# A change to a kernel

A Trainium2 kernel in Tile. Each change is traced through the code before it is run; then its result is given, and at the end why.

## The inputs

From the reference program:

~~~python
D_MODEL = 1024
BATCH = 1
SEQ = 2048
DEPTH = 1
GRID_W = 64
MIX_WIDTH = 2 * D_MODEL
HG_WIDTH = MIX_WIDTH // 2
HG_HEAD_DIM = 128
HG_HEADS = HG_WIDTH // HG_HEAD_DIM
HG_CHUNK = 32
NA_WIDTH = MIX_WIDTH - HG_WIDTH
NA_HEAD_DIM = 64
NA_HEADS = NA_WIDTH // NA_HEAD_DIM
NA_ROWS_MAX = 8
NA_KC = 16
NA_SPAN = 2 * NA_KC
IN_COLS = 5 * HG_WIDTH + 4 * NA_WIDTH
ADA_COLS = 3 * D_MODEL
DEEPNORM_ALPHA = (2 * DEPTH) ** 0.25
DEEPNORM_BETA = (8 * DEPTH) ** -0.25
LN_EPS = 1e-5
RMS_EPS = 1e-6
kernel_name = "hymba_hgrn2_natten_deepnorm_encoder"
_drawn_inputs = setup_inputs
def setup_inputs(seed: int = 0) -> dict:
    key = jax.random.key(seed)
    ks = jax.random.split(key, 12)
    f32 = jnp.float32
    x = jax.random.normal(ks[0], (BATCH, SEQ, D_MODEL), f32)
    c = jax.random.normal(ks[1], (BATCH, D_MODEL), f32)
    ada_w = jax.random.normal(ks[2], (DEPTH, D_MODEL, ADA_COLS), f32) * D_MODEL ** -0.5
    ada_b = jax.random.normal(ks[3], (DEPTH, ADA_COLS), f32) * 0.02
    w_in = jax.random.normal(ks[4], (DEPTH, D_MODEL, IN_COLS), f32) * D_MODEL ** -0.5
    lb_logits = jax.random.normal(ks[5], (2, DEPTH, HG_WIDTH), f32)
    hg_norm_g = 1.0 + 0.02 * jax.random.normal(ks[6], (DEPTH, HG_HEAD_DIM), f32)
    rpb = jax.random.normal(ks[7], (DEPTH, NA_HEADS, 2 * NA_ROWS_MAX - 1, 2 * NA_KC - 1), f32) * 0.1
    w_out = jax.random.normal(ks[8], (DEPTH, MIX_WIDTH, D_MODEL), f32) * (MIX_WIDTH ** -0.5 * DEEPNORM_BETA)
    ln_g = 1.0 + 0.02 * jax.random.normal(ks[9], (DEPTH, D_MODEL), f32)
    ln_b = 0.02 * jax.random.normal(ks[10], (DEPTH, D_MODEL), f32)
    return {"x": x, "c": c, "ada_w": ada_w, "ada_b": ada_b, "w_in": w_in, "lb_logits": lb_logits,
            "hg_norm_g": hg_norm_g, "rpb": rpb, "w_out": w_out, "ln_g": ln_g, "ln_b": ln_b}
def setup_inputs(seed=0):
    import zlib
    import numpy as np
    out = dict(_drawn_inputs(seed))
    spreads = {}
    factors = {'ada_b': 4.584, 'hg_norm_g': 68.912, 'rpb': 62.222, 'ln_g': 22.032, 'ln_b': 23.242}
    for name, (base, spread) in spreads.items():
        noise = np.random.default_rng([zlib.crc32(name.encode()), seed]).standard_normal(out[name].shape)
        drawn = base * np.exp(spread * noise) if base else spread * noise
        out[name] = __import__('jax').numpy.asarray(drawn.astype(out[name].dtype))
    for name, factor in factors.items():
        out[name] = (out[name] * factor).astype(out[name].dtype)
    return out
~~~

## The kernel

This version passes the check below. Parts that the changes do not touch are left out, as marked.

~~~python
import math
from contextlib import ExitStack, contextmanager, nullcontext
from itertools import chain
import concourse.bass as bass
import concourse.tile as tile
from concourse import mybir
from concourse.masks import make_identity
from concourse._compat import with_exitstack
F32 = mybir.dt.float32
F32R = mybir.dt.float32r
U32 = mybir.dt.uint32
AF = mybir.ActivationFunctionType
ALU = mybir.AluOpType
PSUM = bass.MemoryType.PSUM
D = 1024
SEQ = 2048
P = 128
KT = D // P
HALF = 1024
GRP = 512
# ... lines 21 to 26 left out
LN_EPS = 1e-5
PRI = 1500
RMS_EPS = 1e-6
KS = (0, 8, 24, 32)
WR = 4
@with_exitstack
def body(ctx: ExitStack, tc: tile.TileContext, t):
    nc = tc.nc
    dve, act, pool, pe = nc.vector, nc.scalar, nc.gpsimd, nc.tensor
    dma = nc.sync.dma_start
    x, out = t["x"], t["out"]
    cp = ctx.enter_context(tc.tile_pool(name="cp", bufs=1))
    pp = ctx.enter_context(tc.tile_pool(name="pp", bufs=2, space=PSUM))
    main = ctx.enter_context(ExitStack())
    hp = main.enter_context(tc.tile_pool(name="hp", bufs=1))
    wp = main.enter_context(tc.tile_pool(name="wp", bufs=2))
    sh = main.enter_context(tc.tile_pool(name="sh", bufs=2))
    cur = {}
    @contextmanager
    def psum_phase(name, psb, pmap={}):
        with tc.tile_pool(name="p" + name, bufs=1, space=PSUM, reuse_waits="tile") as q:
            cur.update(psum=q, ps=psb, map=pmap)
            yield
    @contextmanager
    def phase(name, bufs, smap={}):
        with tc.tile_pool(name=name, bufs=1, reuse_waits="tile") as p:
            cur.update(pool=p, bufs=bufs, smap=smap)
            yield
    def dram(name, shape, dt=F32):
        if name in t:
            return t[name]
        return nc.dram_tensor(name, shape, dt, kind="Internal").ap()
# ... lines 59 to 61 left out
    c_d = dram("c_d", (D,))
# ... lines 63 to 68 left out
    nv_d = [dram(f"nv{i}", (SEQ, 256)) for i in range(4)]
# ... lines 70 to 78 left out
    def nm(s):
        cnt[0] += 1
        return f"{s}_{cnt[0]}"
    def tl(tag, dt=F32, shape=None):
        if tag in cur["smap"]:
            tag = cur["smap"][tag]
            return sh.tile([P, 512], dt, tag=tag, name=nm(tag), bufs=SH[tag])
        return cur["pool"].tile([P, 512] if shape is None else shape, dt, tag=tag, name=nm(tag), bufs=cur["bufs"].get(tag, 1))
    def short(dt=F32):
        return tl("s", dt)
    def ps(tag="mx"):
        if tag == "pj":
            return pp.tile([P, 512], F32, tag=tag, name=nm("pj"))
        tag = cur["map"].get(tag, tag)
        return cur["psum"].tile([P, 512], F32, tag=tag, name=nm("ps"), bufs=cur["ps"][tag])
    act.preload_act_table_set("natural_log_exp_and_others")
    ident = cp.tile([P, P], F32, name="ident")
    make_identity(nc, ident)
    ones = cp.tile([P, P], F32R, name="ones")
    pool.memset(ones.bitcast(F32), 1.0)
    eps_ln = cp.tile([P, 1], F32, name="eps_ln")
    pool.memset(eps_ln, LN_EPS)
# ... lines 101 to 136 stand in the diff
            mod["h"] = [short(), short()]
            for i in range(2):
                dma(mod["h"][i], c_d[i * 512:(i + 1) * 512].rearrange("(o n) -> o n", o=1).to_broadcast([P, 512]))
        mod[m] = [tl("x"), tl("x")]
        for i in range(2):
            dma(mod[m][i], t["ada_w"][16 + m][:, i * 512:(i + 1) * 512])
    def gate_sum(m):
        at = adab[:, 16 + m:17 + m]
        for i, dst in enumerate((gsum[:, m:m + 1], gatec[:, m:m + 1])):
            w = mod[m][i]
            pinned(dve.tensor_tensor_reduce(w, w, mod["h"][i], scale=1.0, scalar=at, op0=ALU.mult, op1=ALU.add, accum_out=dst))
            at = dst
        if m == KT - 1:
            dma(gate_d.rearrange("m p -> p m"), gatec)
    def rstd_of(dst, var):
        n = dst.shape[1]
        v = cp.tile([P, n], F32, tag=f"rs_v{n}", name=nm("v"), bufs=2)
        dve.tensor_scalar(v, var, 1.0, LN_EPS, op0=ALU.mult, op1=ALU.add)
        l = cp.tile([P, n], F32, tag=f"rs_l{n}", name=nm("l"), bufs=2)
        act.activation(l, v, AF.Ln)
        act.activation(dst, l, AF.Exp, scale=-0.5)
        dve.tensor_mul(l, dst, dst)
        dve.tensor_mul(l, l, v)
        dve.tensor_scalar(l, l, -0.5, 1.5, op0=ALU.mult, op1=ALU.add)
        dve.tensor_mul(dst, dst, l)
    def x_load(g, pre=None):
        xs = []
        for i in range(4):
            xt = [pre if pre and i == 0 else tl("x"), tl("x")]
            r0 = g * GRP + i * P
            for a in range(2):
                dma(xt[a], x[r0:r0 + P, a * 512:(a + 1) * 512])
            xs.append(xt)
        return xs
    def x_stats(xs, pin=lambda x: x):
        mv = cp.tile([P, 4, 2], F32, tag="xmv", name=nm("xmv"), bufs=2)
        for i in range(4):
            x_stat(xs[i], mv[:, i, :], pin)
        return x_rate(mv)
    def x_stat(xt, mv, pin=lambda x: x):
        st = cp.tile([P, 2, 6], F32, tag="bnst", name=nm("bnst"), bufs=4)
        for a in range(2):
            pin(dve.bn_stats(st[:, a, :], xt[a]))
        dve.bn_aggr(mv, st)
    def x_rate(mv):
        r = cp.tile([P, 4], F32, tag="xr", name=nm("xr"), bufs=2)
        rstd_of(r, mv[:, :, 1])
        b = cp.tile([P, 4], F32, tag="xb", name=nm("xb"), bufs=2)
        dve.scalar_tensor_tensor(b, mv[:, :, 0], -1.0, r, op0=ALU.mult, op1=ALU.mult)
        return mv, r, b
    def x_scale(xs, how, a, on_act=2):
        mv, r, b = how
        for i in range(4):
            if i < on_act:
                act.activation(xs[i][a], xs[i][a], AF.Identity, scale=r[:, i:i + 1], bias=b[:, i:i + 1])
            else:
                dve.tensor_scalar(xs[i][a], xs[i][a], mv[:, i, 0:1], r[:, i:i + 1], op0=ALU.subtract, op1=ALU.mult)
    def h_piece(xs, k, hi, lo, early=False):
        pt = ps("hx")
        for i in range(4):
            pe.transpose(pt[:, i * P:(i + 1) * P], xs[i][k // 4][:, (k % 4) * P:(k % 4 + 1) * P], ident)
        tmp = short()
        act.activation(tmp, pt, AF.Identity, scale=scale1[:, k:k + 1], bias=shift[:, k:k + 1])
        if early:
            act.activation(hi, tmp, AF.Copy)
            return lambda: dve.tensor_tensor(lo, tmp, hi, op=ALU.subtract)
        dve.tensor_copy(hi, tmp)
        dve.tensor_tensor(lo, tmp, hi, op=ALU.subtract)
    hts = {}
    def h_alloc():
        for g in range(2):
            for k in range(KT):
                for s in range(2):
                    hts[g, k, s] = hp.tile([P, GRP], F32R, tag=f"h{g}_{k}_{s}", name=nm("h"))
    def load_split(src, nb, alloc=None, pri=PRI, raws=None):
        his, los = [], []
        with tc.high_priority(offset=pri):
            for i in range(nb):
                raw = raws() if raws else wp.tile([P, 512], F32, tag="wraw", name=nm("wr"), bufs=WR)
                dma(raw, src(i))
                if alloc:
                    hi, lo = alloc("wh"), alloc("wl")
                else:
                    hi = wp.tile([P, 512], F32R, tag="whi", name=nm("wh"), bufs=4)
                    lo = wp.tile([P, 512], F32R, tag="wlo", name=nm("wl"), bufs=4)
                act.activation(hi, raw, AF.Copy)
                dve.tensor_tensor(lo, raw, hi, op=ALU.subtract)
                his.append(hi)
                los.append(lo)
        return his, los
    def proj_mm(pz, his, los, g, k):
        wh = his[k // 4][:, (k % 4) * P:(k % 4 + 1) * P]
# ... lines 229 to 237 stand in the diff
                for tp in range(2):
                    for i in range(2):
                        g, o = divmod(((t2 * 2 + tp) * 2 + i) * P, GRP)
                        hh, hl = (hts[g, k, s][:, o:o + P] for s in range(2))
                        for n, (a, b) in enumerate(((hh, wh), (hh, wl), (hl, wh))):
                            pe.matmul(pzs[tp][:, i * 256:(i + 1) * 256], a, b, start=(k == 0 and n == 0 and i == 0), stop=(k == KT - 1 and n == 2), skip_group_check=True)
                if k % 2:
                    if k == KT - 1:
                        for tp, pz in enumerate(pzs):
                            v = tl("vo")
                            with tc.high_priority(offset=PRI):
                                act.activation(v, pz, AF.Copy)
                                r0 = half * HALF + (t2 * 2 + tp) * 256
# ... lines 251 to 257 stand in the diff
    def lower_bounds():
        pinned(dve.tensor_tensor(lbt, lg, lg, op=ALU.subtract))
        act.activation(lbt, lbt, AF.Exp)
        dve.reciprocal(lg, lbt)
        dve.tensor_mul(lbt, lbt, lg)
        dve.tensor_tensor(lbt, lbt, lbt, op=ALU.subtract)
        dve.tensor_scalar(l1m, lbt, -1.0, 1.0, op0=ALU.mult, op1=ALU.add)
        act.activation(l1m, l1m, AF.Ln)
    normg = cp.tile([P, 1], F32, name="normg")
    sfb, pdb, pd_i, msk = [], [], [0], {}
    def hgrn_init():
        p = cur["pool"]
        msk["mskd"] = p.tile([P, 3, 32], F32, tag="mskd", name="mskd")
        dma(msk["mskd"], t["mskd"])
        for i in range(2):
            b = p.tile([P, 2 * P], F32, tag=f"pdb{i}", name=f"pdb{i}")
# ... lines 274 to 277 left out
    def sigmoid(e):
        dve.tensor_scalar_min(e, e, ECAP)
        act.activation(e, e, AF.Ln, bias=1.0)
        act.activation(e, e, AF.Exp, scale=-1.0)
    def rms_out(u, g, o_sb, sg, tok, lag=1):
        sq = tl("t")
        act.activation(sq, o_sb, AF.Square)
# ... lines 285 to 287 left out
        dve.tensor_tensor(sl_, sq, sh_, op=ALU.subtract)
        for _ in range(lag):
            yield
        pss = ps("ss")
        pe.matmul(pss, ones, sh_, start=True, stop=False)
        pe.matmul(pss, ones, sl_, start=False, stop=True)
        r = tl("t")
        act.activation(r, pss, AF.Ln, scale=1.0 / 128.0, bias=eps_rms)
        act.activation(r, r, AF.Exp, scale=-0.5)
        dve.tensor_mul(r, r, o_sb)
        yv = tl("t")
        dve.tensor_tensor(yv, r, sg, op=ALU.mult)
# ... lines 300 to 303 left out
    KUS = 0.68
    def hgrn_dense(u, half, bygroup=False, reload=None, feed=None):
        st = {"e": {}, "q": {}, "v": {}, "sg": {}}
        def out(n, g, pz):
# ... lines 308 to 322 left out
            else:
                with tc.high_priority(offset=PRI):
                    gt = tl("gt")
# ... lines 326 to 329 left out
                sg = tl("sg")
                dve.tensor_tensor(sg, gt, r, op=ALU.mult)
                st["sg"][g] = sg
        for gs in ((0,), (1,)) if bygroup else ((0, 1),):
            for n, c0 in HCOL:
                wv = t["w_in"][(c0 + u * P) // P]
                his, los = feed.take(2) if feed else load_split(lambda i: wv[:, i * 512:(i + 1) * 512], 2)
                for g in gs:
                    pz = ps("pj")
# ... lines 339 to 350 left out
    HTOT = 2 * len(HCOL) * KT * KUS
# ... lines 352 to 492 left out
            po = ps("po")
# ... lines 494 to 542 left out
        for _ in tail:
# ... lines 544 to 546 left out
    def hgrn_tail(u, half, sgs, ubs, decs, qibs, os_, decb_all):
        R = None
# ... lines 549 to 554 left out
        for g in (1, 0):
            po = os_[g]
            pend = []
            for b in range(3, -1, -1):
# ... lines 559 to 568 left out
                R = rn
# ... lines 570 to 593 left out
                po = ps("pc")
# ... lines 595 to 600 left out
        rows = tint.rearrange("a j q r h k -> (a j q) (r h k)").rearrange("(x y) m -> y x m", y=P)
        src = bigt.rearrange("p (o m) -> p o m", o=1).to_broadcast([P, 3, 448])
        pinned(dma(rows[:, :, 0:448], src))
        pinned(dma(rows[:, :, 960:1408], src))
    def bias_rows():
        rp = cp.tile([120, 62], F32, name="rp")
        for hh in range(2):
            src = t["rpb"][0, hh * 15, 0:1]
            pinned(dma(rp[:, hh * 31:hh * 31 + 31], bass.AP(src.tensor, src.offset, [[930, 8], [31, 15], [1, 31]])))
        return rp
    def bias_tables(rp):
        nbt = tl("nb", shape=[P, 3072])
        pool.memset(nbt, BIG)
        def put(j, i0, i1, kc0, dk, s0, ds):
            n = i1 - i0
            o = j * 1024 + i0 * 64 + kc0
            dst = bass.AP(nbt.tensor, nbt[:, o:o + 1].offset, [[nbt.ap[0][0], 120], [64 + dk, n], [32, 2], [1, 16]])
            src = bass.AP(rp.tensor, rp[:, s0:s0 + 1].offset, [list(rp.ap[0]), [ds, n], [31, 2], [1, 16]])
            pinned(dve.tensor_scalar(dst, src, 8.0, None, op0=ALU.mult))
        put(0, 0, 9, 0, 0, 15, -1)
        put(0, 9, 16, 1, 1, 7, 0)
        put(1, 0, 16, 0, 1, 7, 0)
        put(2, 0, 8, 8, 1, 7, 0)
        put(2, 8, 16, 16, 0, 7, -1)
        pinned(dma(nb_d, nbt[0:120]))
    def bias_pair(p):
        src = nb_d[p * 15:(p + 1) * 15].rearrange("r (q m) -> r q m", m=64)
# ... lines 628 to 649 left out
        src, to = nv_d[p2][half * HALF + KS[j], 0:1], nw_d[p2][j, half * (HALF // 2), 0:1]
        paced(dma(flat(to, to.offset, (32 * 256, 16), (1, 32 * 256)), flat(src, src.offset, (GW * 256, 16), (1, 32 * 256))))
    def expand():
        for _ in range(8):
# ... lines 654 to 681 left out
    NCOL = (("q", 5120), ("k", 6144), ("g", 8192))
    NCOL0 = (("k", 6144), ("q", 5120), ("g", 8192))
    def evac(pt):
        raw = tl("raw")
        with tc.high_priority(offset=PRI):
            act.activation(raw, pt, AF.Copy)
        return raw
    class Feed:
# ... lines 690 to 697 left out
                        raw = wp.tile([P, 512], F32, tag="wraw", name=nm("wr"), bufs=WR)
                        dma(raw, wv[:, i * 512:(i + 1) * 512])
                        self.raws[-1].append(raw)
        def split(self, n):
            self.load(n)
            while len(self.tiles) < min(n, len(self.cts)):
                self.tiles.append(([], []))
                for raw in self.raws[len(self.tiles) - 1]:
                    hi = wp.tile([P, 512], F32R, tag="whi", name=nm("wh"), bufs=4)
                    lo = wp.tile([P, 512], F32R, tag="wlo", name=nm("wl"), bufs=4)
                    tc.keep_in_program_order(act.activation(hi, raw, AF.Copy))
                    dve.tensor_tensor(lo, raw, hi, op=ALU.subtract)
                    for x, y in zip(self.tiles[-1], (hi, lo)):
                        x.append(y)
    class Chunks:
        def __init__(self, srcs):
            self.srcs, self.raws, self.tiles, self.taken, self.due = srcs, [], [], 0, []
            self.load(WR)
        def load(self, n):
            while len(self.raws) < min(n, len(self.srcs)):
                with tc.high_priority(offset=PRI):
                    raw = wp.tile([P, 512], F32, tag="wraw", name=nm("wr"), bufs=WR)
                    dma(raw, self.srcs[len(self.raws)])
                    self.raws.append(raw)
        def split(self):
            n = len(self.tiles)
            if n == len(self.srcs):
                return
            raw = self.raws[n]
            hi = wp.tile([P, 512], F32R, tag="whi", name=nm("wh"), bufs=4)
            lo = wp.tile([P, 512], F32R, tag="wlo", name=nm("wl"), bufs=4)
            pinned(act.activation(hi, raw, AF.Copy))
            dve.tensor_tensor(lo, raw, hi, op=ALU.subtract)
            self.tiles.append((hi, lo))
            self.load(n + 1 + WR)
        def free(self, lag=2):
            self.due.append(lag)
        def tick(self):
            self.due = [n - 1 for n in self.due]
            while self.due and self.due[0] <= 0:
                self.due.pop(0)
                self.split()
        def take(self, n):
            self.taken += n
            return Part(self, self.taken - n, 0), Part(self, self.taken - n, 1)
    class Part:
        def __init__(self, feed, at, s):
            self.feed, self.at, self.s = feed, at, s
# ... lines 746 to 752 stand in the diff
            r += [t["w_in"][c // P + u][:, i * 512:(i + 1) * 512] for _, c in NCOL0 for i in range(2)]
        return r + [t["w_in"][c // P][:, i * 512:(i + 1) * 512] for _, c in HCOL for i in range(2)]
    def first_stream(st, feed):
        if st.p % 2 == 0:
            for _ in vproj(t["w_v"][st.p // 2], nv_d[st.p // 2], 0, feed):
                feed.tick()
                yield 2.9
        todo = []
        for n, c in NCOL0:
            his, los = feed.take(2)
            for g in range(2):
                pz = ps("pj")
                for k in range(KT):
                    proj_mm(pz, his, los, g, k)
                    if k == KT - 1:
                        st.raws[n][g] = evac(pz)
                        todo = [(n, g)]
                    if g == 1 and k % 4 == 3:
                        feed.free()
                    feed.tick()
                    if k == 1 and todo:
                        st.piece(*todo.pop())
                    yield KUS
        st.piece(*todo.pop())
    def natten_stream(p, half, feed=None, bygroup=False):
        raws = {n: [None, None] for n, _ in NCOL}
        def gen():
            for gs in ((0,), (1,)) if bygroup else ((0, 1),):
                for n, c in NCOL:
                    if feed:
# ... lines 783 to 786 left out
                        his, los = feed.tiles[i]
                    else:
                        wv = t["w_in"][(c + p * P) // P]
                        his, los = load_split(lambda i: wv[:, i * 512:(i + 1) * 512], 2)
                    for g in gs:
                        pz = ps("pj")
# ... lines 793 to 800 left out
    NLEN = 2 * len(NCOL) * KT * KUS
    VLEN = 8 * 2.9
# ... lines 803 to 808 left out
    KBASE = (0, 4)
    KPIECE = (((0, 8, 0, 0), (8, 12, 1, 0)), ((0, 8, "k0", 0), (8, 12, "k1", 0), (12, 16, 0, 0), (16, 20, 0, 256), (20, 28, 1, 0)))
    keysets = []
    mirrors = []
    class Prep:
# ... lines 814 to 821 left out
        def src(self, n, R):
# ... lines 823 to 870 left out
        def piece(self, n, g):
            if n == "k":
                self.k(g)
                dma(nk_d[self.p][:, 256:768] if g else nk_d[self.p][:, 0:256], self.raws[n][g] if g else self.raws[n][g][:, 256:512])
            elif g:
                dma({"q": nq_d, "g": ng_d}[n][self.p], self.raws[n][g])
            elif n == "q":
                self.q(0)
            else:
                self.gate(0)
# ... lines 881 to 885 left out
    class Natten:
# ... lines 887 to 900 left out
                scs = [ps("sc"), ps("sc")]
# ... lines 902 to 941 left out
        def turned(self, R, ss):
            nch = (TILE[R][1] * 32 + P - 1) // P
            pts = []
            for hh, s in enumerate(ss):
                ptp = ps("pt")
                for c in range(nch):
                    pe.transpose(ptp[:, c * P:(c + 1) * P], s[:, c * P:(c + 1) * P], ident)
                pt = tl("pt")
# ... lines 950 to 958 left out
                self.po[R] = ps("po")
# ... lines 960 to 986 left out
    def natten_woven(st, nxt, pipe, extra=None, finish=False):
# ... lines 988 to 996 left out
        if st.half == 0:
            for i in (0, 2):
# ... lines 999 to 1005 left out
                yield 2
                tasks(i + 1)
            if finish:
                sums(pipe, 0)
                yield 1
            return
        for i in range(0, len(n.order), 2):
            R, js = n.order[i][0], [j for _, j in n.order[i:i + 2]]
            soft = n.scores(R, js)
            pipe.append([n, R, js[0], soft[0]()])
            sums(pipe, 3)
            yield 1
            turn(pipe, 3)
            pipe.append([n, R, js[1], soft[1]()])
            yield 2
            tasks(i)
            turn(pipe, 3)
            yield 1
            tasks(i + 1)
    def turn(pipe, n):
        if len(pipe) >= n:
            m, r, c, ss = pipe[-n]
            pipe[-n][3] = m.turned(r, ss)
    def sums(pipe, keep):
        while len(pipe) > keep:
            m, r, c, pts = pipe.pop(0)
            m.sums(r, c, pts)
    SH = {"e": 8, "q": 4, "vt": 4, "gt": 2, "sg": 4, "bk": 4}
    HPS = ({"tr": 1, "pu": 1, "pa": 1, "pb": 1, "po": 2}, {"ss": "po", "pc": "po"})
    SPS = ({"sc": 2, "pt": 2, "po": 2}, {"hx": "pt"})
# ... lines 1036 to 1042 stand in the diff
    SM0 = {"raw": "e", "Q": "q", "sg": "sg", "e": "e", "q": "q", "vo": "vt", "gt": "gt"}
# ... lines 1044 to 1133 stand in the diff
                st.piece(n, g)
        for _ in range(2):
            feed.free(0)
# ... lines 1137 to 1143 stand in the diff
        pipe, xs = [], {}
        def rows(g):
            xs[g] = x_load(2 + g)
        how = {}
        def stats(g):
            how[g] = x_stats(xs[g], pinned)
        def scale(g, a):
            x_scale(xs[g], how[g], a)
        def piece(g, k):
            a, b = short(F32R), short(F32R)
            h_piece(xs[g], k, a, b)
            dma(hs[k][:, 0, g * GRP:(g + 1) * GRP], a.bitcast(F32))
            dma(hs[k][:, 1, g * GRP:(g + 1) * GRP], b.bitcast(F32))
        slots = {i: [] for i in range(32)}
        slots[0].append((bias_pair, 1))
        for m in range(8):
# ... lines 1160 to 1162 left out
        for g, i in ((0, 10), (1, 21)):
            slots[i].append((rows, g))
            slots[i + 1].append((stats, g))
            slots[i + 2].append((scale, g, 0))
            slots[i + 3].append((scale, g, 1))
            for k in range(KT):
                slots[i + 3 + k].append((piece, g, k))
        for u in range(2, 8):
            slots[4 * u - 6].append((bias_pair, u))
        for w in range(8):
            extra = {i: slots[4 * w + i] for i in range(4)}
            if w < 7:
                nxt = Prep(w + 1, 0, {n: [None, None] for n, _ in NCOL})
                dense, total, steps = first_stream(nxt, feed), NLEN + (0 if w % 2 == 0 else VLEN), 8
            else:
                nxt, dense, total, steps = None, hgrn_dense(0, 0, feed=feed), HTOT, 9
# ... lines 1179 to 1181 left out
    def border_dense(dense):
# ... lines 1183 to 1187 left out
        yield from vstream(1)
# ... lines 1189 to 1195 left out
    def weave(mix, dense, total, steps, last=0, lead=0.0):
        got, done, cum = [], [0.0], 0.0
        def upto(x):
            while done[0] < x and not got:
                try:
                    done[0] += next(dense)
                except StopIteration as e:
                    got.append(e.value)
        share = HTOT / total if last else 1.0
        upto(lead)
        while True:
            try:
                cum += next(mix)
            except StopIteration as e:
                tail = e.value
                break
            upto(lead + (total * share - lead) * cum / steps)
        if last:
            for i, _ in enumerate(tail):
                upto(total * (share + (1 - share) * (i + 1) / last))
        upto(1e9)
# ... lines 1217 to 1227 stand in the diff
                hts[g, k, s] = hp.tile([P, GRP], F32R, tag=f"h{g}_{k}_{s}", name=nm("h"))
                dma(hts[g, k, s].bitcast(F32), hs[k][:, s, g * GRP:(g + 1) * GRP])
    with psum_phase("h", *HPS), phase("h", HB, SMH), tc.manual_schedule(engines={mybir.EngineType.PE}):
        hgrn_init()
        aside.append(wo_prepare())
        aside.append(expand())
        tail = iter(())
        for i in range(16):
            half, u = divmod(i, 8)
            if i < 15:
                nxt = hgrn_dense((i + 1) % 8, (i + 1) // 8, i in (6, 7), reload if i == 6 else None)
                tail, st = weave(hgrn(u, half, st, tail), nxt, HTOT, HSUM, lead=20 * KUS if i == 0 else 0.0)
            else:
                raws, dense = natten_stream(0, 1)
                st0 = Prep(0, 1, raws)
                for n in ("q", "k0", "k1", "g"):
                    st0.fetch(n)
                weave(hgrn(u, half, st, tail), border_dense(dense), BTOT, HSUM, 9)
    wo, parts = {}, {}
    def load_wo(k, n, hi, lo, eng):
        raw = tl("wr")
        dma(raw, t["w_out"][k * P:(k + 1) * P, n * 512:(n + 1) * 512])
        act.activation(hi, raw, AF.Copy)
        eng.tensor_tensor(lo, raw, hi, op=ALU.subtract)
        wo[k, n] = (hi, lo)
    turns = []
    def in_turn(dst, src):
        with ExitStack() as stack:
            for z in turns[-1:] + mirrors[-4:]:
                stack.enter_context(tc.issue_after(z.ins))
            turns.append(pinned(dma(dst, src)))
# ... lines 1259 to 1264 left out
        raw = alloc() if alloc else wp.tile([P, 512], F32, tag="wraw", name=nm("yr"), bufs=WR)
        put(raw.rearrange("p (a b) -> p a b", b=P), yq[q][:, :, tt * P:(tt + 1) * P])
        return raw
    def y_load(tt, q, alloc=None):
        raw = y_raw(tt, q)
        if alloc:
            hi, lo = alloc(), alloc()
        else:
            hi = wp.tile([P, 512], F32R, tag="whi", name=nm("yh"), bufs=4)
            lo = wp.tile([P, 512], F32R, tag="wlo", name=nm("yl"), bufs=4)
        act.activation(hi, raw, AF.Copy)
        pool.tensor_tensor(lo, raw, hi, op=ALU.subtract)
# ... lines 1277 to 1282 left out
    def y_split(*tts, alloc=None):
        for tt in tts:
            for q in range(2):
                if alloc:
                    hi, lo = (tl(z, F32R) for z in alloc)
                else:
                    hi = wp.tile([P, 512], F32R, tag="whi", name=nm("yh"), bufs=4)
                    lo = wp.tile([P, 512], F32R, tag="wlo", name=nm("yl"), bufs=4)
# ... lines 1291 to 1293 left out
    def y_mm(pz, n, q, yhl, i, first, last):
        kk = slice(i * P, (i + 1) * P)
        yh, yl = yhl
        wh, wl = wo[q * 4 + i, n]
# ... lines 1298 to 1306 left out
    def out_stream(tts):
        blocks = [(n, tt) for n in range(2) for tt in tts]
        pz = {}
        def half(b, q, i):
            n, tt = b
            if q == 0 and i == 0:
                pz[b] = ps("pj")
# ... lines 1314 to 1337 left out
        st = cp.tile([P, 2, 6], F32, tag="bnst", name=nm("bnst"), bufs=4)
# ... lines 1339 to 1349 left out
        mv = cp.tile([P, 2], F32, tag="bnmv", name=nm("bnmv"), bufs=4)
# ... lines 1351 to 1358 left out
    NE = 4
# ... lines 1360 to 1363 left out
        st = st0
# ... lines 1365 to 1372 left out
        for _ in range(12):
# ... lines 1374 to 1376 left out
        feed = Feed(cts)
        feed.at = 0
# ... lines 1379 to 1405 left out
        pzs = {}
# ... lines 1407 to 1414 left out
        for src, tag in ((t["ln_g"], "lnc"), (t["ln_b"], "lnc"), (gate_row, "lnd")):
# ... lines 1416 to 1450 left out
    off, low, fw = i // 16 != j // 16, i < 16, i <= j
# ... lines 1452 to 1466 left out
~~~

## The check

Each version is built for the chip and then run in the instruction-level simulator with its race detector on. The run must end, and the outputs must be finite and agree with the reference within bounds. A version can fail by a data race, a semaphore race, a deadlock, NaN or inf, wrong values, a read of memory that it has not written, or a refusal by the build. The simulator fills memory that was never written with NaN and refuses most reads of bytes that still belong to an earlier tile. Tile gives a tile its slot at its first write; tiles of one tag take their slots in the order in which the code first writes them, while other ready work may be reordered; a deadlock over slots is found when the kernel is built.

## Change 1, to the kernel above

~~~diff
--- before.py
+++ after.py
@@ -101,36 +101,17 @@
     eps_rms = cp.tile([P, 1], F32, name="eps_rms")
     pool.memset(eps_rms, RMS_EPS)
     adab = cp.tile([P, 24], F32, name="adab")
-    dma(adab, t["ada_b"])
     adab1 = cp.tile([P, KT], F32, name="adab1")
     shift = cp.tile([P, KT], F32, name="shift")
     scale1 = cp.tile([P, KT], F32, name="scale1")
     gatec = cp.tile([P, KT], F32, name="gatec")
     mod = {}
     def pinned(ins):
-        return tc.keep_in_program_order(ins)
+        return ins if cur.get("manual") else tc.keep_in_program_order(ins)
     def paced(ins):
         mm = next(i for i in reversed(nc.cur_bb.bb.instructions) if i.engine == mybir.EngineType.PE)
         tc.add_manual_dep(ins.ins, mm.name, mybir.DependencyInfo(mybir.DependencyClass.Sync, mybir.DependencyReason.DATA), reason="paced")
         return ins
-    def mod_init():
-        mod["c"] = tl("cb", shape=[P, D])
-        cs = [cp.tile([P, KT], F32, name=f"cs{i}") for i in range(2)]
-        dma(cs[0], t["c"])
-        act.activation(cs[1], cs[0], AF.Exp, scale=-1.0)
-        sigmoid(cs[1])
-        dve.tensor_mul(cs[1], cs[0], cs[1])
-        act.dma_start(c_d.rearrange("(p k) -> p k", k=KT), cs[1])
-        act.dma_start(mod["c"], c_d.rearrange("(o n) -> o n", o=1).to_broadcast([P, D]))
-        dve.tensor_scalar(adab1, adab[:, 8:16], 1.0, 1.0, op0=ALU.mult, op1=ALU.add)
-    def mod_load(k):
-        for j in (k, 8 + k):
-            mod["w", j] = tl("ada", shape=[P, D])
-            dma(mod["w", j], t["ada_w"][j])
-    def mod_sum(k):
-        for j, dst, bias in ((k, shift, adab), (8 + k, scale1, adab1)):
-            w, c = mod["w", j], slice(k, k + 1)
-            pinned(dve.tensor_tensor_reduce(w, w, mod["c"], scale=1.0, scalar=bias[:, c], op0=ALU.mult, op1=ALU.add, accum_out=dst[:, c]))
     gsum = cp.tile([P, KT], F32, name="gsum")
     def gate_load(m):
         if m == 0:
@@ -229,9 +210,9 @@
         wl = los[k // 4][:, (k % 4) * P:(k % 4 + 1) * P]
         for n, (a, b) in enumerate(((wh, hts[g, k, 0]), (wh, hts[g, k, 1]), (wl, hts[g, k, 0]))):
             pe.matmul(pz, a, b, start=(k == 0 and n == 0), stop=(k == KT - 1 and n == 2))
-    def vproj(src, dst, half, feed=None):
-        his, los = feed.take(4) if feed else load_split(lambda i: src[:, i * 512:(i + 1) * 512], 4)
-        for t2 in range(2):
+    def vproj(src, dst, half, feed=None, w=None, t2s=(0, 1)):
+        his, los = w or (feed.take(4) if feed else load_split(lambda i: src[:, i * 512:(i + 1) * 512], 4))
+        for t2 in t2s:
             pzs = [ps("pj"), ps("pj")]
             for k in range(KT):
                 wh, wl = (w[k // 2][:, (k % 2) * 256:(k % 2 + 1) * 256] for w in (his, los))
@@ -251,7 +232,7 @@
                                 dma(dst[r0:r0 + 256].rearrange("(i p) c -> p i c", p=P), v.rearrange("p (i c) -> p i c", c=256))
                     if feed and t2:
                         feed.free(1)
-                    yield None
+                    yield k
     lbt = cp.tile([P, 16], F32, name="lbt")
     l1m = cp.tile([P, 16], F32, name="l1m")
     lg = cp.tile([P, 16], F32, name="lbl")
@@ -746,7 +727,7 @@
         def __getitem__(self, i):
             return self.feed.tiles[self.at + i][self.s]
     def first_srcs():
-        r = [t["w_v"][0][:, i * 512:(i + 1) * 512] for i in range(4)]
+        r = []
         for u in range(1, 8):
             if u % 2 == 0:
                 r += [t["w_v"][u // 2][:, i * 512:(i + 1) * 512] for i in range(4)]
@@ -1036,7 +1017,7 @@
     NPS0 = ({"sp": 4, "po": 1, "hx": 1}, {"sc": "sp", "pt": "sp"})
     NPS = ({"sp": 4, "po": 2}, {"sc": "sp", "pt": "sp"})
     HB = {"c": 3, "qi0": 1, "qi1": 2, "v": 2, "pm": 1, "ub": 1, "Sf": 5, "Sb": 5, "pd": 1, "dec": 4, "decb": 1, "dsuf": 1, "g": 3, "ei": 1, "de": 2, "ke": 1, "kx": 1, "qx": 1, "x": 4, "t": 2, "cl": 3, "rh": 1, "rl": 1}
-    SB_ = {"cb": 1, "ada": 6, "x": 16, "nb": 1}
+    SB_ = {"cb": 1, "ada": 6, "x": 8, "nb": 1}
     NB0 = {"V": 6, "pbuf": 4, "pt": 4, "yv": 1, "bias": 3, "x": 8, "s": 3}
     NB1 = {"V": 6, "pbuf": 5, "pt": 4, "yv": 1, "bias": 3, "Q": 6}
     SMS = {"raw": "e", "s": "sg", "w1": "q", "w2": "vt", "w2l": "gt"}
@@ -1044,90 +1025,226 @@
     SMH = {"e": "e", "q": "q", "vo": "vt", "gt": "gt", "sg": "sg", "raw": "e", "bk": "bk"}
     SM1 = {"px": "gt", "raw": "e", "sg": "sg", "vo": "vt", "bk": "bk", "V2": "q", "wr": "vt"}
     def startup():
-        pre = tl("x")
-        mod_init()
-        xs, how, ws = {0: x_load(0, pre)}, {}, [([], []) for _ in NCOL]
-        mod_load(0)
+        xs = [[tl("x", shape=[P, D]) for _ in range(4)] for _ in range(2)]
+        mv = [cp.tile([P, 4, 2], F32, tag="xmv", name=nm("xmv"), bufs=2) for _ in range(2)]
+        how = [None, None]
+        mod["c"] = tl("cb", shape=[P, D])
+        scratch = tl("nb", shape=[P, 3072])
+        spread, junk = scratch[:, 0:D], scratch[:, D:2 * D]
+        KQG = (1, 0, 2)
         wraw = [[tl("raw"), tl("raw")] for _ in NCOL]
-        def w_load(i, a):
-            dma(wraw[i][a], t["w_in"][NCOL[i][1] // P][:, a * 512:(a + 1) * 512])
-        def w_split(i, a):
+        vraw = [None] * 4
+        ws, vw = [([None, None], [None, None]) for _ in NCOL], ([None] * 4, [None] * 4)
+        rows = {n: [None, None] for n, _ in NCOL}
+        def x_get(g, *tiles):
+            for i in tiles:
+                r0 = g * GRP + i * P
+                dma(xs[g][i], x[r0:r0 + P, :])
+        def ada_get(*js):
+            for j in js:
+                mod["w", j] = tl("ada", shape=[P, D])
+                dma(mod["w", j], t["ada_w"][j])
+        def w_get(a, *blocks):
+            for i in blocks:
+                dma(wraw[i][a], t["w_in"][NCOL[i][1] // P][:, a * 512:(a + 1) * 512])
+        def v_get(i):
+            vraw[i] = wp.tile([P, 512], F32, tag="wraw", name=nm("wr"), bufs=WR)
+            dma(vraw[i], t["w_v"][0][:, i * 512:(i + 1) * 512])
+        def w_high(i, a):
             if i:
-                hi, lo = tl(f"w{i}", F32R), tl("w2l" if i == 2 else "w1", F32R)
+                ws[i][0][a], ws[i][1][a] = tl(f"w{i}", F32R), tl("w2l" if i == 2 else "w1", F32R)
             else:
-                hi = wp.tile([P, 512], F32R, tag="whi", name=nm("wh"), bufs=4)
-                lo = wp.tile([P, 512], F32R, tag="wlo", name=nm("wl"), bufs=4)
-            act.activation(hi, wraw[i][a], AF.Copy)
-            dve.tensor_tensor(lo, wraw[i][a], hi, op=ALU.subtract)
-            ws[i][0].append(hi)
-            ws[i][1].append(lo)
-        for i in range(3):
-            w_load(i, 0)
-        mod_load(1)
-        mod_load(2)
-        how[0] = x_stats(xs[0])
-        x_scale(xs[0], how[0], 0, 4)
-        acc = {(0, 0): ps("pj"), (1, 0): ps("pj"), (2, 0): ps("sc"), (0, 1): ps("sc"), (1, 1): ps("po"), (2, 1): ps("po")}
-        rows = {n: [None, None] for n, _ in NCOL}
-        mv1 = cp.tile([P, 4, 2], F32, tag="xmv", name=nm("xmv"), bufs=2)
-        more = {}
-        def mod_step(k):
-            mod_sum(k)
-            if k + 3 < KT:
-                mod_load(k + 3)
-        def second_x():
-            xs[1] = x_load(1)
-            for i in range(3):
-                w_load(i, 1)
-        def second_stats(*tiles):
+                if a == 0:
+                    for z in range(2):
+                        ws[i][0][z] = wp.tile([P, 512], F32R, tag="whi", name=nm("wh"), bufs=4)
+                        ws[i][1][z] = wp.tile([P, 512], F32R, tag="wlo", name=nm("wl"), bufs=4)
+            act.activation(ws[i][0][a], wraw[i][a], AF.Copy)
+        def w_low(i, a, eng=pool):
+            eng.tensor_tensor(ws[i][1][a], wraw[i][a], ws[i][0][a], op=ALU.subtract)
+        def v_high(i):
+            if i < 2:
+                vw[0][i] = wp.tile([P, 512], F32R, tag="whi", name=nm("wh"), bufs=4)
+                vw[1][i] = wp.tile([P, 512], F32R, tag="wlo", name=nm("wl"), bufs=4)
+            else:
+                vw[0][i], vw[1][i] = tl("bk", F32R), tl("bk", F32R)
+            act.activation(vw[0][i], vraw[i], AF.Copy)
+        def v_low(i):
+            pool.tensor_tensor(vw[1][i], vraw[i], vw[0][i], op=ALU.subtract)
+        def mod_half(j, k):
+            dst, bias = (scale1, adab1) if j else (shift, adab)
+            w, c = mod["w", 8 * j + k], slice(k, k + 1)
+            dve.tensor_tensor_reduce(w, w, mod["c"], scale=1.0, scalar=bias[:, c], op0=ALU.mult, op1=ALU.add, accum_out=dst[:, c])
+        def stat_dve(g, i):
+            x_stat((xs[g][i][:, 0:512], xs[g][i][:, 512:D]), mv[g][:, i, :])
+        def stat_act(g, i):
+            s = cp.tile([P, 3], F32, tag="xsum", name=nm("xsum"), bufs=3)
+            act.activation(junk, xs[g][i], AF.Identity, accum_out=s[:, 0:1])
+            act.activation(s[:, 1:2], s[:, 0:1], AF.Copy, scale=-1.0 / D)
+            act.activation(mv[g][:, i, 0:1], s[:, 0:1], AF.Copy, scale=1.0 / D)
+            act.activation(junk, xs[g][i], AF.Square, bias=s[:, 1:2], accum_out=s[:, 2:3])
+            act.activation(mv[g][:, i, 1:2], s[:, 2:3], AF.Copy, scale=1.0 / D)
+        def rate(g, between=()):
+            r = cp.tile([P, 4], F32, tag="xr", name=nm("xr"), bufs=2)
+            v = cp.tile([P, 4], F32, tag="rs_v4", name=nm("v"), bufs=2)
+            l = cp.tile([P, 4], F32, tag="rs_l4", name=nm("l"), bufs=2)
+            dve.tensor_scalar(v, mv[g][:, :, 1], 1.0, LN_EPS, op0=ALU.mult, op1=ALU.add)
+            act.activation(l, v, AF.Ln)
+            act.activation(r, l, AF.Exp, scale=-0.5)
+            for f, *a in between:
+                f(*a)
+            dve.tensor_mul(l, r, r)
+            dve.tensor_mul(l, l, v)
+            dve.tensor_scalar(l, l, -0.5, 1.5, op0=ALU.mult, op1=ALU.add)
+            dve.tensor_mul(r, r, l)
+            b = cp.tile([P, 4], F32, tag="xb", name=nm("xb"), bufs=2)
+            dve.scalar_tensor_tensor(b, mv[g][:, :, 0], -1.0, r, op0=ALU.mult, op1=ALU.mult)
+            how[g] = r, b
+        def scale_act(g, lo, hi, tiles=(0, 1, 2, 3)):
+            r, b = how[g]
             for i in tiles:
-                x_stat(xs[1][i], mv1[:, i, :])
-            if 3 in tiles:
-                how[1] = x_rate(mv1)
-                x_scale(xs[1], how[1], 0, 4)
-        def head(g, k):
-            return h_piece(xs[g], k, hts[g, k, 0], hts[g, k, 1], True)
-        def split_second():
-            for i in range(3):
-                w_split(i, 1)
+                z = xs[g][i][:, lo:hi]
+                act.activation(z, z, AF.Identity, scale=r[:, i:i + 1], bias=b[:, i:i + 1])
+        def scale_dve(g, lo, hi, tiles):
+            for i in tiles:
+                z = xs[g][i][:, lo:hi]
+                dve.tensor_scalar(z, z, mv[g][:, i, 0:1], how[g][0][:, i:i + 1], op0=ALU.subtract, op1=ALU.mult)
+        def turn_x(g, k):
+            pt = ps("hx")
+            for i in range(4):
+                pe.transpose(pt[:, i * P:(i + 1) * P], xs[g][i][:, k * P:(k + 1) * P], ident)
+            return pt
+        tmps = {}
+        def high(g, k, pt):
+            tmps[g, k] = short()
+            act.activation(hts[g, k, 0], pt, AF.Identity, scale=scale1[:, k:k + 1], bias=shift[:, k:k + 1])
+            act.activation(tmps[g, k], pt, AF.Identity, scale=scale1[:, k:k + 1], bias=shift[:, k:k + 1])
+        def low(g, k, eng):
+            eng.tensor_tensor(hts[g, k, 1], tmps[g, k], hts[g, k, 0], op=ALU.subtract)
+        def dense(acc, g, k):
+            for n, (s, z) in enumerate(((0, 0), (1, 0), (0, 1))):
+                for i in KQG:
+                    pe.matmul(acc[i], ws[i][s][k // 4][:, (k % 4) * P:(k % 4 + 1) * P], hts[g, k, z], start=(k == 0 and n == 0), stop=(k == KT - 1 and n == 2))
+        def values(pzs, k):
+            vh, vl = (w[k // 2][:, (k % 2) * 256:(k % 2 + 1) * 256] for w in vw)
+            hh, hl = hts[0, k, 0], hts[0, k, 1]
+            for part in (((hh, vh), (hh, vl)), ((hl, vh),)):
+                for o in range(4):
+                    for a, w in part:
+                        pe.matmul(pzs[o // 2][:, o % 2 * 256:(o % 2 + 1) * 256], a[:, o * P:(o + 1) * P], w,
+                                  start=(k == 0 and o % 2 == 0 and w is vh and a is hh), stop=(k == KT - 1 and a is hl), skip_group_check=True)
+        cs = [cp.tile([P, KT], F32, name=f"cs{i}") for i in range(2)]
+        dma(cs[0], t["c"])
+        x_get(0, 0, 1)
+        dma(adab, t["ada_b"])
+        x_get(0, 2, 3)
+        ada_get(0)
+        w_get(0, 1)
+        ada_get(8)
+        w_get(0, 0, 2)
+        ada_get(1, 9)
+        v_get(0)
+        ada_get(2, 10)
+        v_get(1)
+        act.activation(cs[1], cs[0], AF.Exp, scale=-1.0)
+        sigmoid(cs[1])
+        dve.tensor_mul(cs[1], cs[0], cs[1])
+        pool.tensor_tensor(spread.rearrange("p (q k) -> p q k", k=KT), ident.rearrange("p (q o) -> p q o", o=1).to_broadcast([P, P, KT]),
+                           cs[1].rearrange("p (o k) -> p o k", o=1).to_broadcast([P, P, KT]), op=ALU.mult)
+        stat_dve(0, 0)
+        stat_act(0, 1)
+        dve.tensor_scalar(adab1, adab[:, 8:16], 1.0, 1.0, op0=ALU.mult, op1=ALU.add)
+        for a in range(2):
+            pc = ps("sc")
+            pe.matmul(pc, ones.bitcast(F32), spread[:, a * 512:(a + 1) * 512], start=True, stop=True)
+            act.activation(mod["c"][:, a * 512:(a + 1) * 512], pc, AF.Copy)
+        stat_dve(0, 2)
+        stat_dve(0, 3)
+        warm = ps("po")
+        for i in range(20):
+            pe.transpose(warm[:, 0:P], xs[0][3][:, 0:P], ident)
+        rate(0, [(mod_half, 0, 0)])
+        w_high(1, 0)
+        w_low(1, 0)
+        scale_act(0, 0, P)
+        mod_half(1, 0)
+        w_high(0, 0)
+        w_low(0, 0)
+        w_high(2, 0)
+        pt = turn_x(0, 0)
+        high(0, 0, pt)
+        w_low(2, 0, dve)
+        mod_half(0, 1)
+        low(0, 0, dve)
+        mod_half(1, 1)
+        scale_act(0, P, 2 * P)
+        v_high(0)
+        v_low(0)
         def asks():
-            more["feed"] = Chunks(first_srcs())
-            more["rp"] = bias_rows()
+            dma(c_d.rearrange("(p k) -> p k", k=KT), cs[1])
+            got["feed"] = Chunks(first_srcs())
+            got["rp"] = bias_rows()
             bias_fill()
             dma(lg, t["lb_logits"])
             dma(normg, t["hg_norm_g"])
         def tables():
-            bias_tables(more["rp"])
+            bias_tables(got["rp"])
             bias_pair(0)
-        order = [(0, 0), (0, 1), (0, 2), (0, 3), (1, 0), (1, 1), (0, 4), (1, 2), (1, 3), (0, 5), (1, 4), (0, 6), (1, 5), (0, 7), (1, 6), (1, 7)]
-        ahead = {(0, 0): [(mod_step, 1)], (0, 1): [(mod_step, 2)], (0, 2): [(mod_step, 3), (second_stats, 0)], (0, 3): [(second_stats, 1, 2, 3)],
-                 (1, 0): [(split_second,)], (1, 1): [(mod_step, 4), (x_scale, xs[0], how[0], 1, 4)], (1, 2): [(mod_step, 5)],
-                 (0, 5): [(mod_step, 6)], (0, 6): [(mod_step, 7)]}
-        after = {(1, 1): [(lambda: x_scale(xs[1], how[1], 1, 4),)], (1, 3): [(asks,)], (0, 6): [(tables,)], (0, 7): [(lambda: more["feed"].split(),)], (1, 6): [(lambda: more["feed"].split(),)]}
-        def piece(g, k):
-            low = head(g, k)
-            for f, *a in ahead.get((g, k), []):
+        got = {}
+        loads = {0: [(w_get, 1, 1, 0, 2), (v_get, 2), (ada_get, 3, 11)], 1: [(ada_get, 4, 12), (x_get, 1, 0, 1)], 2: [(ada_get, 5, 13), (v_get, 3), (ada_get, 6, 14)],
+                 3: [(x_get, 1, 2, 3), (ada_get, 7, 15)]}
+        first = {1: [(scale_act, 0, 2 * P, 4 * P)], 3: [(scale_act, 0, 512, D, (2, 3))], 6: [(scale_act, 1, 0, P)], 7: [(scale_act, 1, P, 512)]}
+        last = {1: [(v_high, 1), (v_low, 1)],
+                2: [(scale_dve, 0, 512, D, (0, 1)), (w_high, 1, 1), (w_low, 1, 1), (w_high, 0, 1), (w_low, 0, 1)],
+                3: [(w_high, 2, 1), (w_low, 2, 1), (v_high, 2), (v_low, 2)],
+                4: [(stat_act, 1, 0)], 5: [(v_high, 3), (v_low, 3), (stat_act, 1, 1), (stat_dve, 1, 2), (stat_dve, 1, 3), (rate, 1)]}
+        def run(jobs):
+            for f, *a in jobs:
                 f(*a)
-            low()
-        mod_step(0)
-        second_x()
-        w_split(0, 0)
-        piece(0, 0)
-        w_split(1, 0)
-        w_split(2, 0)
-        for n, (g, k) in enumerate(order):
-            if n + 1 < len(order):
-                piece(*order[n + 1])
-            for f, *a in after.get((g, k), []):
-                f(*a)
-            for i in range(3):
-                proj_mm(acc[i, g], *ws[i], g, k)
-        for gg in range(2):
-            for i in range(3):
-                rows[NCOL[i][0]][gg] = evac(acc[i, gg])
-        feed = more["feed"]
-        return rows, feed
-    def first_half(raws, feed):
+        acc, pzs = {1: ps("pj"), 0: ps("pj"), 2: ps("sc")}, [ps("po"), ps("po")]
+        for k in range(KT):
+            run(loads.get(k, []))
+            if k + 2 < KT:
+                mod_half(0, k + 2)
+                mod_half(1, k + 2)
+            run(first.get(k, []))
+            dense(acc, 0, k)
+            if k < KT - 1:
+                pt = turn_x(0, k + 1)
+                high(0, k + 1, pt)
+                low(0, k + 1, pool)
+                run(last.get(k, []))
+                values(pzs, k)
+        pt = turn_x(1, 0)
+        rows["k"][0] = evac(acc[1])
+        high(1, 0, pt)
+        for i, n in ((0, "q"), (2, "g")):
+            rows[n][0] = tl("raw")
+            dve.tensor_copy(rows[n][0], acc[i])
+        low(1, 0, dve)
+        values(pzs, KT - 1)
+        acc = {1: ps("sc"), 0: ps("pj"), 2: ps("pj")}
+        for k in range(KT):
+            if k < KT - 1:
+                pt = turn_x(1, k + 1)
+                high(1, k + 1, pt)
+                low(1, k + 1, dve)
+            if k == 0:
+                scale_dve(1, 512, D, (0, 1, 2, 3))
+                for tp in range(2):
+                    v = tl("vo")
+                    if tp:
+                        act.activation(v, pzs[tp], AF.Copy)
+                    else:
+                        dve.tensor_copy(v, pzs[tp])
+                    dma(nv_d[0][tp * 256:(tp + 1) * 256].rearrange("(i p) c -> p i c", p=P), v.rearrange("p (i c) -> p i c", c=256))
+                asks()
+            if k == 3:
+                tables()
+            dense(acc, 1, k)
+        for i, n in ((1, "k"), (0, "q"), (2, "g")):
+            rows[n][1] = evac(acc[i])
+        return rows, got["feed"], vw
+    def first_half(raws, feed, vw):
         st = Prep(0, 0, raws)
         for n, _ in NCOL0:
             for g in range(2):
@@ -1137,7 +1254,9 @@
         feed.tick()
         for j in (0, 1, 3):
             st.table("top", j)
-        for _ in vproj(t["w_v"][0], nv_d[0], 0, feed):
+        for k in vproj(None, nv_d[0], 0, None, vw, (1,)):
+            if k < 4:
+                feed.free(1)
             feed.tick()
         for c in range(3):
             st.v(c)
@@ -1217,11 +1336,13 @@
         return tail, got[0]
     h_alloc()
     with tc.manual_schedule(engines={mybir.EngineType.PE}):
-        with psum_phase("st", *SPS), phase("st", SB_, SMS), tc.manual_schedule(engines={getattr(mybir.EngineType, e) for e in ("PE", "SP", "Activation", "DVE")}):
-            raws, feed = startup()
+        with psum_phase("st", *SPS), phase("st", SB_, SMS), tc.manual_schedule(engines={getattr(mybir.EngineType, e) for e in ("PE", "SP", "Activation", "DVE", "Pool")}):
+            cur["manual"] = True
+            raws, feed, vw = startup()
+            cur["manual"] = False
         with psum_phase("n0", *NPS0), phase("n0", NB0, SM0):
             natten_init(4, 0)
-            st = first_half(raws, feed)
+            st = first_half(raws, feed, vw)
     def reload(g):
         for k in range(KT):
             for s in range(2):
~~~

### Trace

1. Hunks in order.
 - Setup: `dma(adab, ...)` moves into `startup`. `pinned` becomes a no-op while `cur["manual"]` is true. `mod_init`, `mod_load` and `mod_sum` are removed.
 - `vproj`: takes ready tiles through `w=` and a `t2s` range, and yields `k`.
 - `first_srcs`: the list loses the four chunks of `w_v[0]`.
 - `SB_`: `"x"` goes from 16 to 8 slots. The context lines show `SMS` unchanged.
 - `startup`: rewritten. It uses [P, D] x tiles, `mod["c"]` by a matmul with `ones`, scratch in tag `nb`, V weights in `whi`/`wlo` and `bk`, V output in `vo`, and accumulators in `pj`, `sc` and `po`.
 - `first_half`: takes `vw` and runs only `t2 = 1`.
 - The start phase adds Pool to the manually ordered engines.

2. `adab`. Its writer is now `dma(adab, t["ada_b"])` on SP, after the first two x tiles. Its readers are the `adab1` add and `mod_half`, both traced later. `adab1` is written before `rate(0, [(mod_half, 0, 0)])` and before `mod_half(1, 0)`. Every read has a traced writer before it, so this closes.

3. Space for x. Before, 16 tiles of 512 fp32 take 16 × 2048 = 32768 bytes per partition. Now 8 tiles of 1024 fp32 take 8 × 4096 = 32768. The growth is zero.

4. Does the broadcast of c give the right layout? `spread[p, q*8+k] = ident[p, q] * cs[p, k]`. The ones matmul sums over p and gives `cs[q, k]` at column q*8+k on every partition. The old path wrote `c_d` as `(p k)` and broadcast it, which is the same order. Column halves of 512 fp32 are one bank each. The Pool operands are all in SBUF. `c_d` itself is still written, in `asks`, for `gate_load`. Closed.

5. PSUM banks. `SPS` gives sc 2, pt 2 and po 2, and `pp` gives pj 2, so 8 banks. The two `pc` tiles take sc. `warm` takes one po. `acc` takes pj, pj, sc, and `pzs` takes po, po. The second po tile of `pzs` reuses the slot of `warm` or the free one, and `warm` has its last access before it. For g = 1, `acc[1]` takes an sc slot whose `pc` was already evacuated; `acc[0]` and `acc[2]` take the pj slots after their evacuations, traced earlier. No cycle is found here.

6. Two groups in one bank for `values`: bank `pzs[0]` holds o = 0 and o = 1. Start is set only for k = 0, o = 0 with `hh, vh`. That clears the bank, and o = 1 then finds clear bits on its own columns and overwrites, as the Trainium skill's PSUM page states for disjoint columns. Closed.

7. Slots of `ada` (6). Before the loop come 0, 8, 1, 9, 2, 10, exactly 6. At k = 0, tiles 3 and 11 need the slots of 0 and 8, whose only readers are `mod_half(0,0)` and `mod_half(1,0)`, traced before the loop. At k = 1, tiles 4 and 12 need those of 1 and 9, read before the loop. At k = 2, tiles 5 and 13 need 2 and 10, read at k = 0; tiles 6 and 14 need 3 and 11, read at k = 1. At k = 3, tiles 7 and 15 need 4 and 12, read at k = 2. No DMA waits for something that SP must issue later.

8. Slots of the weight splits. `w1` maps to q: hi and lo for two halves make 4 of 4. `w2` maps to vt: 2 of 4. `w2l` maps to gt: 2 of 2. `whi` takes `ws[0]` twice and `vw[0]` twice, 4 of 4, and `wlo` the same. `raw` maps to e with 8: six `wraw` tiles and then six rows. The first row is written after `wraw` tiles had their `w_low`, so releases come first.

9. The remaining V weights: `vw[0][i], vw[1][i] = tl("bk", F32R), tl("bk", F32R)` for i = 2, 3. Which pool and how many slots does tag `bk` have here? `tl` tests `if tag in cur["smap"]`. The phase is `phase("st", SB_, SMS)`, and `SMS = {"raw": "e", "s": "sg", "w1": "q", "w2": "vt", "w2l": "gt"}`. There is no `bk` key; only the maps of other phases, such as `SMH` and `SM1`, have it. So the branch to `sh`, where `SH["bk"]` is 4, is not taken. The tile comes from the `st` pool with `bufs=cur["bufs"].get("bk", 1)`. `SB_` is `{"cb": 1, "ada": 6, "x": 8, "nb": 1}`, so the count is 1. Four live tiles share one slot.

10. Run of i = 2 after k = 3. `act.activation(vw[0][2], vraw[2], AF.Copy)` is the first write of `vw[0][2]` and takes the only slot. Next `pool.tensor_tensor(vw[1][2], vraw[2], vw[0][2], op=ALU.subtract)` is the first write of `vw[1][2]` and needs a slot of `bk`. The slot is released only when all accessors of `vw[0][2]` are done. One of them is this very Pool instruction, which reads `vw[0][2]`. The instruction must therefore finish before it may start.

11. Can another order save it? The cycle lies within one instruction, so no reordering helps. Later accessors make it tighter: `values(pzs, 4)` reads `vw[0][2]` and `vw[1][2]` together, and `vproj(None, nv_d[0], 0, None, vw, (1,))` reads both again in the next phase. Did `pool` or `cur` change between? `cur.update` is called by the phase itself, and `startup` only sees `cur["manual"] = True` added. Nothing alters the map or the counts.

12. Tag `vo` is missing from `SMS` as well, so its count is 1. v for tp = 0 is written by DVE and read by its DMA; v for tp = 1 is written by ACT after that DMA. The two never have to live together, so `vo` only serialises.

13. Lifetime across phases: tiles 2 and 3 of `vw` would also be read by `first_half` after the `st` pool is closed. That comes from the same missing mapping. How the builder treats it is not printed, and the slot cycle stands without it.

14. Forecast: the slot cycle on `bk` is certain on every schedule and is met at the build, before any value is computed. The late read of a closed pool's tiles ranks behind it. The expected outcome is a deadlock over the single `bk` slot, reported when the kernel is built.

Verdict before the run: it deadlocks (chance of passing: 3 in 100).

### Result

The version deadlocked.

~~~text
DeadlockException: Deadlock detected!
Tile bk_114_457 (needed by I-459, InstTensorTensor from kernel.py::1072) is waiting for a slot of tag 'bk' of pool 'st' (bufs=1); all of that tag's slots are held by bk_113_456.
If the tiles on a line above must be live at the same time, raise bufs= for their tag or give some of them another tag.
  line 1584, in kernel: with tile.TileContext(nc, schedule_with_timeline_sim=True) as tc:
~~~

## Trying a fix

Steps 9 and 10 found this fault. The message's I-459 is the `w_low`-style subtract in `v_low`: it first writes `bk_113_457`'s counterpart `bk_114_457` and reads `bk_113_456`, which holds the one `bk` slot of `st`. Four shared slots are needed, kept into `first_half`; `SMS` likewise lacks `vo` (step 12).

~~~diff
--- before.py
+++ after.py
@@ -1021,5 +1021,5 @@
     NB0 = {"V": 6, "pbuf": 4, "pt": 4, "yv": 1, "bias": 3, "x": 8, "s": 3}
     NB1 = {"V": 6, "pbuf": 5, "pt": 4, "yv": 1, "bias": 3, "Q": 6}
-    SMS = {"raw": "e", "s": "sg", "w1": "q", "w2": "vt", "w2l": "gt"}
+    SMS = {"raw": "e", "s": "sg", "w1": "q", "w2": "vt", "w2l": "gt", "bk": "bk", "vo": "vt"}
     SM0 = {"raw": "e", "Q": "q", "sg": "sg", "e": "e", "q": "q", "vo": "vt", "gt": "gt"}
     SMH = {"e": "e", "q": "q", "vo": "vt", "gt": "gt", "sg": "sg", "raw": "e", "bk": "bk"}
~~~

`SH` gives `bk` four slots for exactly four live tiles, in a pool that outlives `st` and so stays open for the reads in `first_half`; `SM0` does not use `bk`. In `vt`, two `w2` and two `vo` tiles make four of four. `st` loses two private tags, and `sh` should grow by nothing, as later phases use both tags. What remains is a fault in the rewritten startup that the build never reached, likely small. Chance of passing: 81 in 100.

The patched version passed the check.

The run confirms that four shared `bk` slots end the deadlock and that the whole version passes; it was not run on a chip. The patch cures the fault and gives up no part of the change. Two details stand apart. `"vo": "vt"` was not tested alone, so its need is unproven. The paragraph before the patch names "`bk_113_457`'s counterpart"; the message has no such tile, only `bk_113_456` and `bk_114_457`.

## Why change 1 failed

The deciding rule is in `tl`: a tag goes to `sh` only `if tag in cur["smap"]`; otherwise it gets `cur["bufs"].get(tag, 1)` slots of the phase's own pool. One slot cannot serve an instruction that reads one tile of a tag and first writes another, since the read must finish before the slot is released.

Before the change, no printed line asked for `bk` in the start phase: the V chunks came through `feed.take(4)` and the `whi` and `wlo` tiles of `Chunks`.

On a chip. The build stops while the instructions are being ordered, so no program exists and nothing reaches a chip.

The trace in hindsight. The forecast was right. Steps 9 and 10 decided it, and both hold: the lookup of the slot count, and the cycle inside one Pool instruction.

Step 2 leaves out a reader of `adab`: `gate_sum` takes `adab[:, 16 + m:17 + m]`. The lines that call it are left out. If they are traced after the start phase, they follow the load, and the conclusion of the step is not changed.

Step 13, the read by `first_half` after `st` is closed, was not run, because the build stopped earlier. The patched version does not have that late read, since its `bk` tiles come from `sh`, which is entered in `main` and stays open. Step 12's claim that a single `vo` slot only serialises was not run either, as the patch moved both tags together.

To carry over. When a change first uses a tag inside a phase, look it up in that phase's own map and slot counts, not in another phase's. Compare the count found there, which is one by default, with the tiles of the tag that must be live together. With one slot, an instruction that reads one tile of the tag while first writing another is already a deadlock. Whatever the count, look for reads of a tile of the phase's own pool after the phase closes.
